# A change to a kernel

A Trainium2 kernel in raw Bass. Each change is traced through the code before it is run; then its result is given, and at the end why.

## The inputs

From the reference program:

~~~python
D_MODEL = 1024
BATCH = 1
SEQ = 512
DEPTH = 2
CHUNK = 64
N_META = 16
N_A_LAYERS = DEPTH // 2
N_B_LAYERS = DEPTH - N_A_LAYERS
D_RNN = 3 * D_MODEL // 2
N_LRU_BLOCKS = 16
LRU_BLOCK = D_RNN // N_LRU_BLOCKS
LRU_C = 8.0
CONV_A_WIDTH = 4
N_FOX_HEADS = 16
FOX_HEAD_DIM = D_MODEL // N_FOX_HEADS
Q_BLOCK = 128
D_FF = ((8 * D_MODEL // 3 + 255) // 256) * 256
CONV_F_WIDTH = 3
DN_ALPHA = (2 * DEPTH) ** 0.25
DN_BETA = (8 * DEPTH) ** -0.25
LN_EPS = 1e-5
HEAD_DIM = 64
NORM_EPS = 1e-6
D_FF_2 = 2752
A_HEADS = 6
A_WIDTH = 384
A_DECAY_LORA = 32
A_AAA_LORA = 32
A_GATE_LORA = 64
A_MV_LORA = 16
A_GN_EPS = 64e-5
A_SLAB = (384, 384, 384, 32, 32, 64)
A_IN = 1280
B_HEADS = 6
B_WIDTH = 384
B_KV_LATENT = 128
B_IDX_HEADS = 8
B_IDX_DIM = 64
B_TOPK_MAX = 256
B_QUERY_BLOCK = 128
B_SLAB = (384, 128, 512, 64, 8)
B_IN = 1096
C_HEADS = 4
C_WIDTH = 256
C_CHUNK = 128
C_ROPE_BASE = 10000.0
C_SLAB = (256, 256, 256, 256)
C_IN = 1024
D_MIX = 1024
N_IN = 3400
def setup_inputs(seed=0):
    out = dict(first_inputs(seed))
    for name, value in second_inputs(seed + 1).items():
        if name != "x":
            out[name + "_2"] = value
    return out
def setup_inputs(seed=0):
    import zlib
    import numpy as np
    out = dict(_drawn_inputs(seed))
    spreads = {}
    factors = {'a_b_r': 8.0,
     'a_b_i': 8.0,
     'f_conv_b': 3.07,
     'ffn1_norm_2': 3.091,
     'rwkv_w2_2': 2.676,
     'rwkv_a0_2': 2.773,
     'rwkv_k_k_2': 7.607,
     'rwkv_k_a_2': 4.726,
     'rwkv_ln_w_2': 5.591,
     'rwkv_ln_b_2': 8.0,
     'rwkv_vres_mu_2': 11.649,
     'rwkv_v0_2': 17.129,
     'dsa_kv_norm_2': 8.0,
     'ffn2_norm_2': 4.489,
     'final_norm_2': 7.888}
    for name, (base, spread) in spreads.items():
        noise = np.random.default_rng([zlib.crc32(name.encode()), seed]).standard_normal(out[name].shape)
        drawn = base * np.exp(spread * noise) if base else spread * noise
        out[name] = __import__('jax').numpy.asarray(drawn.astype(out[name].dtype))
    for name, factor in factors.items():
        out[name] = (out[name] * factor).astype(out[name].dtype)
    return out
~~~

## The kernel

This version passes the check below. Parts that the changes do not touch are left out, as marked.

~~~python
import concourse.bass as bass
from concourse import mybir
from contextlib import ExitStack, contextmanager
import math
import numpy as np
FP32 = mybir.dt.float32
FP32R = mybir.dt.float32r
ALU = mybir.AluOpType
ACT = mybir.ActivationFunctionType
AX = mybir.AxisListType
P = 128
D = 1024
# ... lines 13 to 30 left out
HD = 64
QB = 128
NEG = -1.0e30
SCALE = HD ** -0.5
class Span:
    def __init__(self, tokens):
        self.tokens = tokens
        self.banks = -(-tokens // 512)
        self.width = tokens // self.banks
    def psum(self, ps, bank, row=0, rows=P):
# ... lines 41 to 49 left out
        ins.then_inc(self.sem, 1)
        self.n += 1
        return ins
    def wait(self):
        self.eng.wait_ge(self.sem, self.base + self.n)
@contextmanager
def stage(nc, name, *signals):
    sems = {s: nc.alloc_semaphore(f"{name}_{s}") for s in signals}
    with nc.Block() as block:
        yield block, sems
    nc.clear_and_free_semaphores(list(sems.values()))
    nc.all_engine_barrier()
def vector_columns():
    cols, at = {}, 0
    def add(name, n):
        nonlocal at
        cols[name] = (at, n)
        at += n
    for k in range(4):
        add(f"a_conv_w{k}", N_RNN)
    for n in ("a_conv_b", "a_b_r", "a_b_i", "a_lambda"):
        add(n, N_RNN)
    for l in range(2):
# ... lines 73 to 102 left out
        self.ps = ctx.enter_context(nc.psum_tensor("psum", [P, 8, 512], FP32))
# ... lines 104 to 114 left out
def lru_stage(nc, m, d, following):
# ... lines 116 to 120 left out
    tokens = [f"x{k}_loaded" for k in range(KT)]
# ... lines 122 to 128 left out
    with stage(nc, "lru", "loaded0", "loaded1", "loaded2", "loaded3", "mix_loaded", "x_hi", "x_lo", "w_hi", *tokens, "vec_loaded", "const",
# ... lines 130 to 133 left out
        def _(sp):
# ... lines 135 to 142 left out
            for k in range(KT):
                sp.dma_start(m.x[:, k, :], d["x"][:, k, :]).then_inc(s[tokens[k]], 16)
# ... lines 145 to 175 left out
        def _(pe):
            def unit(u):
# ... lines 178 to 180 left out
                for h in range(2):
                    cols = slice(h * HALF, (h + 1) * HALF)
                    for k in range(KT):
                        w = slice(k * P, (k + 1) * P)
# ... lines 185 to 190 left out
            def mix(g):
# ... lines 192 to 194 left out
                for j in range(3):
                    for gate, (out, psum) in enumerate((("r_out", "r_psum"), ("i_out", "i_psum"))):
                        if 3 * g + j:
                            pe.wait_ge(s[out], 3 * g + j)
                        own, other = [slice((6 * gate + 2 * j + n) * P, (6 * gate + 2 * j + n + 1) * P) for n in range(2)]
                        t = 3 * g + j
                        for h in range(2):
                            cols = slice(h * HALF, (h + 1) * HALF)
# ... lines 203 to 222 left out
            for k in range(6):
                w = slice(k * P, (k + 1) * P)
# ... lines 225 to 229 left out
        def _(act):
            def split_hi(u):
# ... lines 232 to 234 left out
                w = slice(0, KT * P if u < U else following[u - U].shape[1])
# ... lines 236 to 303 left out
            for k in range(KT):
                act.wait_ge(s[tokens[k]], 16)
# ... lines 306 to 315 left out
            for g in range(G):
                for j in range(3):
# ... lines 318 to 322 left out
                    elif g == 0:
# ... lines 324 to 356 left out
        def _(dve):
            own = Own(dve, s["vec_own"])
            def split_lo(u):
                dve.wait_ge(s["w_hi"], u + 1)
                w = slice(0, KT * P if u < U else following[u - U].shape[1])
# ... lines 362 to 477 left out
class Rms:
    SIGNALS = ("x_hi", "x_lo", "squared", "summed", "sq_psum", "std_ready", "rstd_ready")
    def __init__(self, nc, m, s, x, gain, p, extra=0):
        self.nc, self.m, self.s, self.x, self.gain, self.p = nc, m, s, x, gain, p
        self.split = KT * p + extra
        self.half = slice(0, S1.width - META), slice(S1.width - META, SEQ)
# ... lines 484 to 522 left out
class Stream:
# ... lines 524 to 531 left out
    def place(self, u):
        w = slice(0, self.cols(u))
# ... lines 534 to 569 left out
    def multiply(self, pe, u, bank, x, k0, start, stop, ready=None, tiles=None, both_halves=None):
        pe.wait_ge(self.s["w_lo"], u + 1)
        (hi, lo), n = self.place(u), self.cols(u) // P
        tiles = tiles or (0, n)
        for k in range(*tiles):
            if ready:
                pe.wait_ge(ready[0], ready[1] + k + 1)
            w = slice(k * P, (k + 1) * P)
# ... lines 578 to 582 left out
        if tiles[1] == n:
            last.then_inc(self.s["unit_done"], 1)
class LayerNorm:
    SIGNALS = ("sum_psum", "sq_psum", "mean_ready", "mean_square", "var_ready", "std_ready", "rstd_ready", "centred",
               "scaled", "x_ready", "x_hi", "x_lo")
    def __init__(self, nc, m, s, name, l, split, halves=0, scaled=0, tiles=0):
# ... lines 589 to 591 left out
        self.halves, self.scaled, self.tiles = halves, scaled, tiles
        self.cols = [slice(h * S1.width, (h + 1) * S1.width) for h in range(2)]
# ... lines 594 to 634 left out
    def affine(self, act, h, k):
        n = self.tiles + KT * h + k + 1
# ... lines 637 to 643 left out
    def rest(self, dve, h, k):
        if self.split:
            dve.wait_ge(self.s["x_ready"], self.tiles + KT * h + k + 1)
# ... lines 647 to 722 left out
def chain_stage(nc, m, d, name, what, carried=False):
# ... lines 724 to 726 left out
    NO, NV, NR, GATE, TURN, INDEX, LOW = 15, 2, 10, 13, 9, 8, 9
    REST = FT2 - 1
    N = NO + NV + NR
# ... lines 730 to 732 left out
    C, IH = 3, 8
    ix = Dsa(m)
    heads = [(b, h) for b in (1, 2, 3) for h in range(IH)]
    PAIRS = len(heads) // 2
    half = lambda h: slice(HD * (h % 2), HD * (h % 2) + HD)
    inverse = [m.wide[:, c * SEQ:(c + 1) * SEQ] for c in range(C)]
    mv, mv_pad = m.wide[:, C * SEQ:(C + 1) * SEQ], m.acc
# ... lines 740 to 745 left out
    with stage(nc, name, *Stream.SIGNALS, *Rms.SIGNALS, "y_hi", "y_lo", "scaled", "silu_ready", "product", "hidden",
# ... lines 747 to 778 left out
        def _(pe):
# ... lines 780 to 791 left out
            def halves(rms):
                def piece(u, h, k):
                    (hi, lo), w = st.place(u), slice(k * P, (k + 1) * P)
# ... lines 795 to 838 left out
            def turn_values():
                pe.wait_ge(s["ss_read"], C)
# ... lines 841 to 847 left out
            def out_bank(part, t):
                if t >= 2:
                    pe.wait_ge(s["out_ready"], part.o + t - 1)
                elif part.o:
                    pe.wait_ge(s["out_ready"], part.o)
                return 6 + t % 2
            for part, rms in zip(parts, norm):
# ... lines 855 to 871 left out
                elif part.kind == "mix_out":
# ... lines 873 to 875 left out
                elif part.kind == "mix_in":
                    first_units(part, rms, (0, 1))
                    for u in range(2, N):
# ... lines 879 to 883 left out
                        elif SCORED <= u < SCORED + PAIRS:
                            for n in range(2):
                                score(2 * (u - SCORED) + n)
                        elif u == SUMMED:
# ... lines 888 to 890 left out
                        elif u == SUMMED + 2:
                            pe.wait_ge(s["ss_read"], 1)
                            head_sums(2)
                        elif u == TURNED:
# ... lines 895 to 898 left out
        def _(act):
# ... lines 900 to 939 left out
            elif parts[0].kind == "mix_out":
# ... lines 941 to 954 left out
            for part, rms, following in zip(parts, norm, follows):
# ... lines 956 to 963 left out
                if part.kind == "ffn":
                    st.split_hi(act, u + 4)
                    for t in range(FT2):
                        act.wait_ge(s["scaled"], part.h + t + 1)
                        mid, rows = m.mid[t % 2], slice(0, P if t < REST else HD)
# ... lines 969 to 978 left out
                elif part.kind == "mix_in":
                    for v in range(N):
# ... lines 981 to 1007 left out
                        if place_of[GATE + 1] + 4 <= v < place_of[GATE + 1] + 4 + C:
                            c = v - place_of[GATE + 1] - 4
                            act.wait_ge(s["shifted"], c + 2)
                            nc.scalar.activation(inverse[c], rwkv[:, C + c, :], ACT.Square,
                                                 scale=m.col(f"rwkv_k_k{part.layer}", c)).then_inc(s["sq_ready"], 1)
                    for c in range(C):
# ... lines 1014 to 1030 left out
        def _(dve):
# ... lines 1032 to 1101 left out
            elif parts[0].kind == "mix_out":
# ... lines 1103 to 1118 left out
            for part, rms, following in zip(parts, norm, follows):
# ... lines 1120 to 1129 left out
                if part.kind == "ffn":
                    st.split_lo(dve, u + 4)
                    for t in range(FT2):
# ... lines 1133 to 1136 left out
                        rows, gate, up = (slice(0, P), slice(0, P), bank + 1) if t < REST else (slice(0, HD), slice(HD, P), bank)
# ... lines 1138 to 1160 left out
                elif part.kind == "mix_in":
# ... lines 1162 to 1164 left out
                    for v, unit in enumerate(MIX_ORDER):
# ... lines 1166 to 1174 left out
                        elif unit >= NO:
# ... lines 1176 to 1225 left out
def attention_stage(nc, m, d, following):
    at = m.attend
    PAIRS, NQ, HALF = HEADS1 // 2, SEQ // QB, S1.width
    FIRST = [(q, h) for h in range(2) for q in range(4)]
    BANKS = (0, 1, 2, 4, 3, 5, 1, 0)
    halves = [slice(h * HALF, (h + 1) * HALF) for h in range(2)]
# ... lines 1232 to 1246 left out
    STEPS = PAIRS * NQ
    LAST, SMALL = NQ - 1, 2 * QB
    queries = lambda i: slice(META + i * QB, META + (i + 1) * QB)
# ... lines 1250 to 1259 left out
    scores = [m.ps[:, 2 + 2 * hh:4 + 2 * hh, :].rearrange("p b t -> p (b t)") for hh in range(2)]
# ... lines 1261 to 1267 left out
    with stage(nc, "attend", "loaded0", "loaded1", "loaded2", "loaded3", "bias0", "bias1", "c_stored",
# ... lines 1269 to 1308 left out
        def _(pe):
            def forget(h, k):
                w = slice(k * HEADS1, (k + 1) * HEADS1)
# ... lines 1312 to 1315 left out
            def piece(unit, h, k, bank):
                (hi, lo), w = place(unit), slice(k * P, (k + 1) * P)
# ... lines 1318 to 1349 left out
            def score(s):
# ... lines 1351 to 1360 left out
                for a, b in ((0, min(nk, 512)), (512, nk)):
                    if b <= a:
                        continue
                    for hh in range(2):
                        lo = 64 * hh
                        last = nc.tensor.matmul(scores[hh][:, a:b], qT[j][lo:lo + HD, queries(i)], kT[j][lo:lo + HD, a:b],
# ... lines 1367 to 1369 left out
            def score0(t):
                j = t % 2
                for hh in range(2):
                    lo = 64 * hh
                    nc.tensor.matmul(scores[hh][0:META, SMALL:SMALL + META], qT[j][lo:lo + HD, 0:META],
                                     kT[j][lo:lo + HD, 0:META], start=True, stop=False)
                for hh in range(2):
                    nc.tensor.matmul(scores[hh][0:META, SMALL:SMALL + META], m.ident[0:META, 0:META], m.causal[0:META, 0:META],
# ... lines 1378 to 1415 left out
            def weigh(s):
                t, i = s // NQ, s % NQ
                j, to = t % 2, slice(META, META + QB) if i == 0 else slice(0, QB)
# ... lines 1419 to 1444 left out
            for s in range(STEPS):
                t, i = s // NQ, s % NQ
                if s + 1 < STEPS:
# ... lines 1448 to 1485 left out
        def _(act):
# ... lines 1487 to 1518 left out
            def keep_turned(s, hh):
# ... lines 1520 to 1523 left out
                if i < LAST:
                    rest = slice(full, full + QB + (META if i == 0 else 0))
# ... lines 1526 to 1581 left out
            for s in range(STEPS):
# ... lines 1583 to 1605 left out
        def _(dve):
# ... lines 1607 to 1614 left out
            def stabilise(s):
# ... lines 1616 to 1619 left out
                for hh in range(2):
# ... lines 1621 to 1625 left out
                    nc.vector.tensor_tensor_reduce(out=logits(s, hh)[:, 0:nk], in0=scores[hh][:, 0:nk], in1=hidden(t, hh)[:, 0:nk],
                                                   scale=1.0, scalar=4.0 * NEG, op0=ALU.add, op1=ALU.max,
                                                   accum_out=peak(s, hh)).then_inc(s_["masked"], 1)
                if i == 0:
                    for hh in range(2):
                        nc.vector.tensor_tensor_reduce(out=logits0(t, hh), in0=scores[hh][0:META, SMALL:SMALL + META],
# ... lines 1632 to 1658 left out
            def finish(s):
                t, i = s // NQ, s % NQ
                cols = queries(i) if i else slice(0, META + QB)
# ... lines 1662 to 1715 left out
            for s in range(STEPS):
# ... lines 1717 to 1719 left out
                if s + 1 < STEPS:
# ... lines 1721 to 1723 left out
                if s + 1 < STEPS:
# ... lines 1725 to 1729 left out
            finish(STEPS - 1)
# ... lines 1731 to 1796 left out
def layer_stage(nc, m, d, l, following):
# ... lines 1798 to 1818 left out
    squares = [m.convs[:, j, :] for j in range(2)]
    total, squared = [m.rows[:, j, :] for j in range(2)]
    cols = [slice(h * HALF, (h + 1) * HALF) for h in range(2)]
    m.kept, m.kept_gate = m.kept_for[l]
    with stage(nc, f"layer{l}", *Stream.SIGNALS, *LayerNorm.SIGNALS, "preloaded", "half_done", "out_ready", "summed", "square",
# ... lines 1824 to 1844 left out
        def _(pe):
            def product(u, h, bank, src, k0, k, start, stop):
                hi, lo = st.place(u)
                w = slice(k * P, (k + 1) * P)
# ... lines 1849 to 1853 left out
            def multiply(u, bank, src, k0, start, stop, halves=(0, 1), tiles=None):
                pe.wait_ge(s["w_lo"], u + 1)
                n = st.cols(u) // P
                for k in range(*(tiles or (0, n))):
# ... lines 1858 to 1907 left out
        def _(act):
            def square(p, t, h=None):
# ... lines 1910 to 1914 left out
                nc.scalar.activation(view(squares[n % 2]), view(m.x[:, t, :]), ACT.Square).then_inc(s["square"], 1)
# ... lines 1916 to 1968 left out
        def _(dve):
            own = Own(dve, s["own"])
            def empty(p, t, h=None):
# ... lines 1972 to 1986 left out
                if t == 0:
                    nc.vector.tensor_copy(squared, squares[n % 2]).then_inc(s["squares_summed"], 1)
                else:
                    dve.wait_ge(s["squares_summed"], n - 1)
                    nc.vector.tensor_tensor(view(squared), view(squared), view(squares[n % 2]), ALU.add).then_inc(
# ... lines 1992 to 2074 left out
class Select:
# ... lines 2076 to 2079 left out
    def rounds(self, dve, count):
        for _ in range(count):
            i, r = self.n // self.ROUNDS, self.n % self.ROUNDS
            if i == len(self.BLOCKS):
                return
            score = self.w.score[self.BLOCKS[i]]
            if self.n:
                dve.wait_ge(self.s["marked"], self.n)
            self.nc.vector.max(self.w.top, score).then_inc(self.s["found"], 1)
            dve.wait_ge(self.s["found"], self.n + 1)
            self.nc.vector.match_replace(score, self.w.top, score, TAKEN).then_inc(self.s["marked"], 1)
            self.n += 1
            if r == self.ROUNDS - 1:
                dve.wait_ge(self.s["marked"], self.n)
                self.nc.vector.tensor_scalar(score, score, 0.5 * (HIDDEN + TAKEN), NEG, ALU.is_gt, ALU.mult).then_inc(
                    self.s["keys_ready"], 1)
# ... lines 2096 to 2100 left out
class Rwkv:
    def __init__(self, m):
        three = lambda ap: ap.rearrange("p (n t) -> p n t", t=SEQ)
        low, high, ring, wide, work = m.low, m.high, m.ring[:, :, :].rearrange("p a b -> p (a b)"), m.wide, m.work[:, :, :].rearrange("p a b -> p (a b)")
        N = 3 * SEQ
        at = lambda t, i: three(t[:, i:i + N])
        self.r, self.k, self.v = at(low, 0), at(low, N), at(low, 2 * N)
        self.lo = low[:, 3 * N:3 * N + SEQ]
        self.el = at(high, 0)
        self.logw, self.cum, self.prev = at(high, N), at(high, 2 * N), at(high, 3 * N)
        self.a, self.g, self.kk, self.neg = at(ring, 0), at(ring, N), at(ring, 2 * N), at(ring, 3 * N)
        self.sv = self.prev
        self.prod = [ring[:, 4 * N + j * SEQ:4 * N + (j + 1) * SEQ] for j in range(3)]
        self.bonus = self.inverse = at(wide, 0)
        self.mv = wide[:, N:N + SEQ]
        self.lo_w = wide[:, N + SEQ:N + SEQ + 768]
        S = 3 * P
        cut = lambda t, start, n: [t[:, start + i * S:start + (i + 1) * S] for i in range(n)]
        slots = (cut(high, N, 15) + cut(ring, 3 * N, 9) + cut(wide, N, 6) + cut(work, 0, 11)
                 + cut(m.y[:, :, :].rearrange("p a b -> p (a b)"), 0, 11) + cut(m.reset, 0, 1) + cut(low, 3 * N, 1))
        take = lambda n: [slots.pop(0) for _ in range(n)]
        self.M, self.N = take(4), take(4)
# ... lines 2123 to 2126 left out
        state = take(1)[0]
        self.state = [state[:, i * 3 * HD:(i + 1) * 3 * HD].rearrange("p (n v) -> p n v", v=HD) for i in range(2)]
def rwkv_prepare_stage(nc, m, layer, d):
    w = Rwkv(m)
    C, LW = 3, layer == 1
# ... lines 2132 to 2136 left out
    with stage(nc, f"rwkv_prep{layer}", "z_psum", "z_out", "cum_ready", "exp_out", "prod_ready", "bonus_psum", "v_saved", "own",
               "scaled") as (block, s):
        @block.tensor
        def _(pe):
            for c in range(C):
# ... lines 2142 to 2149 left out
            for c in range(C):
# ... lines 2151 to 2154 left out
        def _(act):
            for c in range(C):
                for n, (q, kind) in enumerate(opened):
# ... lines 2158 to 2160 left out
                    elif kind == "a":
                        ins = nc.scalar.activation(w.a[:, c, :], z_bank(c, q), ACT.Sigmoid, bias=col("a0", c))
                    elif kind == "v":
# ... lines 2164 to 2167 left out
            for c in range(C):
# ... lines 2169 to 2176 left out
        def _(dve):
            own = Own(dve, s["own"])
            for c in range(C):
                own.then(nc.vector.scalar_tensor_tensor(w.kk[:, c, :], w.k[:, c, :], col("k_k", c), w.inverse[:, c, :], ALU.mult,
                                                        ALU.mult))
            for c in range(C):
# ... lines 2183 to 2200 left out
            for c in range(C):
# ... lines 2202 to 2216 left out
def rwkv_recurrence_stage(nc, m, layer):
    w = Rwkv(m)
    H, C, STEPS, CHUNKS = 6, 3, 4, 8
    half = lambda i: slice(64 * (i % 2), 64 * (i % 2) + 64)
    cols = lambda h: slice(h * HD, (h + 1) * HD)
    six = lambda M: M.rearrange("p (h f) -> p h f", f=HD)
    three = lambda M: M.rearrange("p (n t) -> p n t", t=P)
    three64 = lambda M: M.rearrange("p (n f) -> p n f", f=HD)
    spread = lambda mask: mask.unsqueeze(1).broadcast_to([P, H, HD])
    spread2 = lambda mask: mask.unsqueeze(1).unsqueeze(1).broadcast_to([P, 2, C, HD])
    bank = lambda t, i: m.ps[:, 4 * (t % 2) + i, 0:C * P]
    split = lambda t, i, j=0: m.ps[:, 4 * (t % 2) + i:4 * (t % 2) + i + 2, j * C * HD:(j + 1) * C * HD]
    by_parity = lambda M: M.rearrange("p (n e f) -> p e n f", e=2, f=HD)
    by_bank = lambda ps: ps.rearrange("p e (n f) -> p e n f", f=HD)
    chunk = lambda x, h, t, c: x[half(h), h // 2, t * P + 64 * c:t * P + 64 * c + 64]
    pairs = [(h, c) for n in range(3) for h, c in ((2 * n, 0), (2 * n + 1, 1), (2 * n, 1), (2 * n + 1, 0))]
    blocks = [(h, c) for h in range(H) for c in range(2)]
    ident = lambda c: m.ident[half(c), half(c)]
    s_bank = lambda q: m.ps[:, 2 + q % 2, 0:C * HD].rearrange("p (n v) -> p n v", v=HD)
    ys_bank = lambda q: m.ps[:, 6 + q % 2, 0:C * HD].rearrange("p (n t) -> p n t", t=HD)
    of_chunk = lambda M, q: three64(M[q // 2])[:, 3 * (q % 2):3 * (q % 2) + 3, :]
    state = lambda q: of_chunk(w.N, 0) if q == 1 else w.state[q % 2]
    by_c = lambda x, t: x[:, :, t * P:(t + 1) * P].rearrange("p n (c i) -> p n c i", c=2)
    ends = lambda t: by_c(w.el, t)[:, :, :, 63:64]
    chunks_first = lambda x: x.rearrange("p n c i -> p c n i")
    with stage(nc, f"rwkv_rec{layer}", "v_turned", "b_turned", "k_turned", "a_turned", "tok_v", "tok_b", "tok_k", "tok_a",
               "ab_ba", "ab_out", "ak_rb", "rk", "low", "edges", "up", "one_added", "MAK", "MRB", "MRK", "g1", "h1", "z1", "g2",
               "h2", "z2", "g3", "z3", "t3", "q3", "z4", "t4", "q4", "z5", "g1_out", "h1_out", "z1_out", "g2_out", "h2_out",
               "z2_out", "g3_out", "z3_out", "t3_out", "q3_out", "z4_out", "t4_out", "q4_out", "z5_out", "x0", "x0_out",
               "u0", "u0_out", "w", "w_out", "scaled", "decays", "m_made", "m_out", "r_added", "n_out", "yv", "yv_out", "s_made",
               "s_out", "ys_made", "ys_out", *Select.SIGNALS) as (block, s):
        @block.gpsimd
        def _(pool):
            def masked(dst, src, mask):
                return nc.gpsimd.tensor_tensor(six(dst), six(src), spread(mask), ALU.mult)
            for lanes in ((0, 1), (2, 3)):
                for t in lanes:
                    if t >= 2:
                        pool.wait_ge(s["m_out"], t - 1)
                    nc.gpsimd.tensor_tensor(w.DE[t % 2].rearrange("p (c n f) -> p c n f", c=2, f=HD), spread2(m.eye64),
                                            chunks_first(ends(t)).broadcast_to([P, 2, C, HD]), ALU.mult).then_inc(
# ... lines 2258 to 2268 left out
        def _(pe):
# ... lines 2270 to 2283 left out
            def to_tokens(dst, src, t):
                for n in range(C):
                    last = nc.tensor.transpose(dst[:, n * P:(n + 1) * P], src[:, n, t * P:(t + 1) * P], m.ident[:, :])
                return last
            def tokens(t):
                if t >= 2:
                    pe.wait_ge(s["r_added"], t - 1)
                to_tokens(bank(t, 0), w.v, t).then_inc(s["v_turned"], 1)
                to_tokens(bank(t, 1), w.kk, t).then_inc(s["a_turned"], 1)
                if t >= 2:
                    pe.wait_ge(s["n_out"], t - 1)
                    pe.wait_ge(s["yv_out"], t - 1)
                pe.wait_ge(s["scaled"], t + 1)
                to_tokens(bank(t, 2), three(w.aE[t % 2]), 0).then_inc(s["b_turned"], 1)
                to_tokens(bank(t, 3), three(w.kE[t % 2]), 0).then_inc(s["k_turned"], 1)
            def scores(t):
                pe.wait_ge(s["tok_v"], t + 1)
                pe.wait_ge(s["tok_a"], t + 1)
                features(split(t, 0), w.kk, w.a, t)
                pe.wait_ge(s["tok_b"], t + 1)
                pe.wait_ge(s["tok_k"], t + 1)
                features(split(t, 2), w.a, w.kk, t).then_inc(s["ab_ba"], 1)
            def squares(t):
                j = t % 2
                pe.wait_ge(s["low"], t + 1)
                pe.wait_ge(s["up"], t + 1)
                product(bank(t, 2), w.HA[j], w.GA[j]).then_inc(s["g1"], 1)
                product(bank(t, 3), w.GA[j], w.HA[j]).then_inc(s["h1"], 1)
            def more_scores(t):
                pe.wait_ge(s["ab_out"], t + 1)
                features(split(t, 0), w.k, w.kk, t)
                features(split(t, 0, 1), w.a, w.r, t).then_inc(s["ak_rb"], 1)
            def last_scores(t):
                pe.wait_ge(s["MAK"], t + 1)
                pe.wait_ge(s["MRB"], t + 1)
                features(split(t, 0), w.k, w.r, t).then_inc(s["rk"], 1)
            def fourths(t):
                j = t % 2
                pe.wait_ge(s["g1_out"], t + 1)
                pe.wait_ge(s["h1_out"], t + 1)
                product(bank(t, 2), w.HB[j], w.GB[j]).then_inc(s["g2"], 1)
                product(bank(t, 3), w.GB[j], w.HB[j]).then_inc(s["h2"], 1)
            def first_sum(t):
                j = t % 2
                pe.wait_ge(s["one_added"], t + 1)
                pe.wait_ge(s["MRK"], t + 1)
                product(bank(t, 1), w.GB[j], w.ZA[j]).then_inc(s["z1"], 1)
            def eighths(t):
                j = t % 2
                pe.wait_ge(s["g2_out"], t + 1)
                pe.wait_ge(s["h2_out"], t + 1)
                product(bank(t, 2), w.HA[j], w.GA[j]).then_inc(s["g3"], 1)
                pe.wait_ge(s["z1_out"], t + 1)
                product(bank(t, 1), w.GA[j], w.ZB[j]).then_inc(s["z2"], 1)
            def inputs(t):
                pe.wait_ge(s["MRK"], t + 1)
                product(bank(t, 0), w.MAK[t % 2], w.tok_v[t % 2]).then_inc(s["x0"], 1)
            def sixteens(t):
                pe.wait_ge(s["g3_out"], t + 1)
                pe.wait_ge(s["z2_out"], t + 1)
                product(bank(t, 1), w.GB[t % 2], w.ZA[t % 2]).then_inc(s["z3"], 1)
            def across16(t):
                j = t % 2
                pe.wait_ge(s["edges"], t + 1)
                pe.wait_ge(s["z3_out"], t + 1)
                flip(bank(t, 2), w.ZB[j]).then_inc(s["t3"], 1)
                product(bank(t, 3), w.E1[j], w.ZB[j]).then_inc(s["q3"], 1)
            def thirties(t):
                j = t % 2
                pe.wait_ge(s["t3_out"], t + 1)
                pe.wait_ge(s["q3_out"], t + 1)
                product(bank(t, 1), w.HA[j], w.HB[j]).then_inc(s["z4"], 1)
            def across32(t):
                j = t % 2
                pe.wait_ge(s["z4_out"], t + 1)
                flip(bank(t, 2), w.ZA[j]).then_inc(s["t4"], 1)
                product(bank(t, 3), w.E2[j], w.ZA[j]).then_inc(s["q4"], 1)
            def sixties(t):
                j = t % 2
                pe.wait_ge(s["t4_out"], t + 1)
                pe.wait_ge(s["q4_out"], t + 1)
                product(bank(t, 1), w.HA[j], w.HB[j]).then_inc(s["z5"], 1)
# ... lines 2366 to 2371 left out
            def solutions(t):
                j = t % 2
                pe.wait_ge(s["z5_out"], t + 1)
                pe.wait_ge(s["x0_out"], t + 1)
                product(bank(t, 2), w.ZB[j], w.X0[j]).then_inc(s["u0"], 1)
                product(bank(t, 0), w.ZB[j], w.tok_a[j]).then_inc(s["w"], 1)
            def transitions(t):
                j = t % 2
                pe.wait_ge(s["w_out"], t + 1)
                by_chunk(split(t, 0), (w.W[j], w.tok_b[j]))
                by_chunk(split(t, 0, 1), (w.W[j], w.MRB[j])).then_inc(s["m_made"], 1)
                pe.wait_ge(s["u0_out"], t + 1)
                by_chunk(split(t, 2), (w.tok_k[j], w.tok_v[j]), (w.tok_b[j], w.U0[j]))
                by_chunk(split(t, 2, 1), (w.tok_v[j], w.MRK[j]), (w.U0[j], w.MRB[j])).then_inc(s["yv"], 1)
            def next_state(q):
                if q >= 2:
                    pe.wait_ge(s["s_out"], q - 1)
                for h in range(H):
                    last = nc.tensor.matmul(s_bank(q)[half(h), h // 2, :], of_chunk(w.M, q)[half(h), h // 2, :],
                                            state(q)[half(h), h // 2, :], start=True, stop=True)
                last.then_inc(s["s_made"], 1)
            def state_to_out(q):
                t, c = q // 2, q % 2
                if q >= 3:
                    pe.wait_ge(s["ys_out"], q - 2)
                elif q == 1:
                    pe.wait_ge(s["yv_out"], STEPS)
                for h in range(H):
                    last = nc.tensor.matmul(ys_bank(q)[half(h), h // 2, :], state(q)[half(h), h // 2, :], chunk(w.r, h, t, c),
                                            start=True, stop=True)
                last.then_inc(s["ys_made"], 1)
            for lanes in ((0, 1), (2, 3)):
                for t in lanes:
                    tokens(t)
                for t in lanes:
                    scores(t)
                for t in lanes:
                    squares(t)
                for t in lanes:
                    more_scores(t)
                for t in lanes:
                    fourths(t)
                for t in lanes:
                    last_scores(t)
                for t in lanes:
                    first_sum(t)
                for t in lanes:
                    eighths(t)
                for t in lanes:
                    inputs(t)
                for t in lanes:
                    sixteens(t)
                for t in lanes:
                    across16(t)
                for t in lanes:
                    thirties(t)
                for t in lanes:
                    across32(t)
                for t in lanes:
                    sixties(t)
                for t in lanes:
                    solutions(t)
                for t in lanes:
                    transitions(t)
            pe.wait_ge(s["n_out"], STEPS)
            pe.wait_ge(s["r_added"], STEPS)
            for q in range(1, CHUNKS):
                if q + 1 < CHUNKS:
                    next_state(q)
                else:
                    pe.wait_ge(s["s_out"], q - 1)
                state_to_out(q)
        @block.scalar
        def _(act):
            def take(dst, src, made, out, t):
                act.wait_ge(s[made], t + 1)
                nc.scalar.copy(dst, src).then_inc(s[out], 1)
            for lanes in ((0, 1), (2, 3)):
                for t in lanes:
                    if t >= 2:
                        act.wait_ge(s["yv"], t - 1)
                    take(w.tok_v[t % 2], bank(t, 0), "v_turned", "tok_v", t)
                    take(w.tok_a[t % 2], bank(t, 1), "a_turned", "tok_a", t)
# ... lines 2455 to 2485 left out
                for t in lanes:
                    take(w.N[t].rearrange("p (c n f) -> p c n f", c=2, f=HD), by_bank(split(t, 2)), "yv", "n_out", t)
                    take(chunks_first(by_c(w.v, t)), by_bank(split(t, 2, 1)), "yv", "yv_out", t)
        @block.vector
        def _(dve):
            select = Select(nc, m, s)
            def masked(dst, src, mask):
                return nc.vector.tensor_tensor(by_parity(dst), by_bank(src), spread2(mask), ALU.mult)
            def added(dst, old, t, made, out):
                dve.wait_ge(s[made], t + 1)
                nc.vector.tensor_tensor(dst, bank(t, 1), old, ALU.add).then_inc(s[out], 1)
            def decayed(t):
                if t >= 2:
                    dve.wait_ge(s["k_turned"], t - 1)
                for dst, src in ((w.aE, w.a), (w.kE, w.k)):
                    last = nc.vector.tensor_tensor(dst[t % 2].rearrange("p (n c i) -> p n c i", c=2, i=HD), by_c(src, t),
                                                   ends(t).broadcast_to([P, C, 2, HD]), ALU.mult)
                last.then_inc(s["scaled"], 1)
            for t in (0, 1):
                decayed(t)
            select.rounds(dve, 3)
            for lanes in ((0, 1), (2, 3)):
                for t in lanes:
                    dve.wait_ge(s["ab_ba"], t + 1)
                    masked(w.GA[t % 2], split(t, 0), m.low16).then_inc(s["low"], 1)
                    masked(w.HA[t % 2], split(t, 2), m.up16).then_inc(s["up"], 1)
                select.rounds(dve, 2)
                for t in lanes:
                    dve.wait_ge(s["ak_rb"], t + 1)
# ... lines 2515 to 2518 left out
                select.rounds(dve, 2)
# ... lines 2520 to 2522 left out
                select.rounds(dve, 2)
                for t in lanes:
                    dve.wait_ge(s["one_added"], t + 1)
                    added(w.ZB[t % 2], w.ZA[t % 2], t, "z1", "z1_out")
                if 0 in lanes:
                    for t in (2, 3):
                        decayed(t)
                select.rounds(dve, 2)
                for t in lanes:
                    dve.wait_ge(s["z1_out"], t + 1)
                    added(w.ZA[t % 2], w.ZB[t % 2], t, "z2", "z2_out")
                select.rounds(dve, 2)
                for t in lanes:
                    dve.wait_ge(s["z2_out"], t + 1)
                    added(w.ZB[t % 2], w.ZA[t % 2], t, "z3", "z3_out")
                select.rounds(dve, 2)
                for t in lanes:
                    dve.wait_ge(s["z3_out"], t + 1)
                    added(w.ZA[t % 2], w.ZB[t % 2], t, "z4", "z4_out")
                select.rounds(dve, 2)
                for t in lanes:
                    dve.wait_ge(s["z4_out"], t + 1)
                    added(w.ZB[t % 2], w.ZA[t % 2], t, "z5", "z5_out")
                select.rounds(dve, 3)
                for t in lanes:
                    dve.wait_ge(s["m_made"], t + 1)
                    dve.wait_ge(s["decays"], t + 1)
                    nc.vector.tensor_tensor(w.M[t].rearrange("p (c n f) -> p c n f", c=2, f=HD), by_bank(split(t, 0)),
                                            w.DE[t % 2].rearrange("p (c n f) -> p c n f", c=2, f=HD), ALU.add).then_inc(
                        s["m_out"], 1)
                    r = chunks_first(by_c(w.r, t))
                    nc.vector.tensor_tensor(r, r, by_bank(split(t, 0, 1)), ALU.add).then_inc(s["r_added"], 1)
                if 0 in lanes:
                    select.rounds(dve, 5)
            dve.wait_ge(s["yv_out"], STEPS)
            dve.wait_ge(s["n_out"], STEPS)
            for q in range(1, CHUNKS):
                t, now = q // 2, slice(64 * q, 64 * q + 64)
                if q + 1 < CHUNKS:
                    dve.wait_ge(s["s_made"], q)
                    nc.vector.tensor_tensor(state(q + 1), s_bank(q), of_chunk(w.N, q), ALU.add).then_inc(s["s_out"], 1)
                dve.wait_ge(s["ys_made"], q)
                nc.vector.tensor_tensor(w.v[:, :, now], w.v[:, :, now], ys_bank(q), ALU.add).then_inc(s["ys_out"], 1)
                select.rounds(dve, 1)
            select.rounds(dve, 3 * Select.ROUNDS)
class Late:
    def __init__(self, m):
        ring = m.ring[:, :, :].rearrange("p a b -> p (a b)")
        slot = lambda t, i: t[:, i * SEQ:(i + 1) * SEQ]
        self.qlat = m.low[:, 0:6 * SEQ].rearrange("p (n t) -> p n t", t=SEQ)
        self.olat = m.high[:, 0:6 * SEQ].rearrange("p (n t) -> p n t", t=SEQ)
        self.logits = [slot(m.high, 6 + j) for j in range(4)]
        self.probT = [slot(m.high, 10 + j) for j in range(2)]
        self.c_tok = slot(m.high, 12).rearrange("p (n f) -> p n f", f=P)
        self.c_square = slot(m.high, 13)
        self.both = m.wide[:, 6 * SEQ:6 * SEQ + 768]
        self.up, self.down = self.both[:, 0:384], self.both[:, 384:768]
        self.centred = [slot(ring, c) for c in range(3)]
        self.squares = [m.work[:, c, 0:SEQ] for c in range(3)]
# ... lines 2582 to 2587 left out
def mixers_end_stage(nc, m, layer, d):
    w, e = Rwkv(m), Late(m)
    C, H, NB, NK = 3, 6, SEQ // QB, SEQ // P
    NT = SEQ // P
    half = lambda h: slice(64 * (h % 2), 64 * (h % 2) + 64)
# ... lines 2593 to 2599 left out
    NA, NR = len(dsa), len(ret)
# ... lines 2601 to 2605 left out
    N, SB, LB = len(stream), 3, 4
# ... lines 2607 to 2611 left out
    with stage(nc, f"mixers_end{layer}", "w_loaded", "const_loaded", "ahead_loaded", "ahead_hi", "ahead_lo", "mean_psum", "centred", "f_squared", "f_sums", "f_root",
# ... lines 2613 to 2626 left out
        def _(pe):
# ... lines 2628 to 2661 left out
            def transpose(u):
# ... lines 2663 to 2666 left out
                else:
                    pe.wait_ge(s["normed"], C)
# ... lines 2669 to 2694 left out
            for c in range(C):
# ... lines 2696 to 2710 left out
            for c in range(C):
                pe.wait_ge(s["f_squared"], c + 1)
                last = sums(m.ps[:, 5, 4 + 2 * NT * c:4 + 2 * NT * (c + 1)], e.squares[c])
            last.then_inc(s["f_sums"], 1)
            pe.wait_ge(s["c_factor"], 1)
            pe.wait_ge(s["centred"], C)
# ... lines 2717 to 2735 left out
            for c in range(C):
# ... lines 2737 to 2740 left out
            for i, (kind, u) in enumerate(stream):
                if i < R0:
                    continue
                if i > R0 and i + SB - 1 < N:
# ... lines 2745 to 2758 left out
                elif u == RET_FIRST:
                    pe.wait_ge(s["y_factor"], 1)
                    spread(m.ps[:, 7, :], e.y_factor[:, 0:2 * NT]).then_inc(s["y_spread"], 1)
                elif u == RET_SECOND:
                    pe.wait_ge(s["y_normed"], 1)
                    spread(m.ps[:, 7, :], e.y_factor[:, 2 * NT:4 * NT]).then_inc(s["y_spread"], 1)
                elif u == NA - 2:
# ... lines 2766 to 2768 left out
                elif u == NA - 1:
                    pe.wait_ge(s["evicted"], N)
# ... lines 2771 to 2776 left out
        def _(act):
# ... lines 2778 to 2793 left out
            for c in range(C):
                act.wait_ge(s["centred"], c + 1)
                nc.scalar.activation(e.squares[c], e.centred[c], ACT.Square).then_inc(s["f_squared"], 1)
# ... lines 2797 to 2802 left out
            nc.scalar.activation(e.factor, m.ps[:, 5, 4:4 + 2 * NT * C], ACT.Sqrt, scale=1.0 / HD, bias=m.eps[:, 2:3]).then_inc(
# ... lines 2804 to 2809 left out
            for u, (b, h) in enumerate(dsa):
# ... lines 2811 to 2822 left out
                elif u == ALL_RET:
                    keep_retained(1)
                elif u == RET_SUMS:
# ... lines 2826 to 2831 left out
        def _(pool):
            for c in range(C):
# ... lines 2834 to 2841 left out
        def _(dve):
# ... lines 2843 to 2861 left out
            def negate(i):
                if i < N and stream[i][0] == "dsa":
# ... lines 2864 to 2875 left out
            for c in range(C):
# ... lines 2877 to 2891 left out
            for c in range(C):
# ... lines 2893 to 2897 left out
            for i, (kind, u) in enumerate(stream):
                if i < R0:
                    continue
                if i + 1 < N:
# ... lines 2902 to 2920 left out
                elif u == RET_FIRST:
                    to_retained_out(0)
                elif u == RET_SECOND:
                    to_retained_out(1)
                elif u == NA - 1:
# ... lines 2926 to 2974 left out
def layout(a):
# ... lines 2976 to 3036 left out
    for n in range(N_LRU):
        at = slice(n % 4 * LRU, (n % 4 + 1) * LRU)
        mix[n // 4, 0, at, at], mix[n // 4, 1, at, at] = a["a_w_r"][0, n], a["a_w_i"][0, n]
    twice = [np.r_[128:192, 128:192], np.r_[256:288, 256:288, 96:128, 96:128], np.r_[192:256, 192:256]]
    A["lru_mix"] = np.stack([np.concatenate([mix[n, q, rows, to * P:(to + 1) * P] for q in range(2) for to in range(3)
                                             for rows in (slice(to * P, (to + 1) * P), twice[to])], axis=1) for n in range(4)])
# ... lines 3043 to 3064 left out
def kernel(**inputs):
    import concourse.bacc as bacc
    from concourse.bass_utils import run_bass_kernel_spmd
    a = {k: np.asarray(v) for k, v in inputs.items()}
# ... lines 3069 to 3074 left out
~~~

## The check

Each version is built for the chip and then run in the instruction-level simulator with its race detector on. The run must end, and the outputs must be finite and agree with the reference within bounds. A version can fail by a data race, a semaphore race, a deadlock, NaN or inf, wrong values, a read of memory that it has not written, or a refusal by the build. The simulator fills memory that was never written with NaN and refuses most reads of bytes that still belong to an earlier tile.

## Change 1, to the kernel above

~~~diff
--- before.py
+++ after.py
@@ -58,7 +58,6 @@
     with nc.Block() as block:
         yield block, sems
     nc.clear_and_free_semaphores(list(sems.values()))
-    nc.all_engine_barrier()
 def vector_columns():
     cols, at = {}, 0
     def add(name, n):
~~~

### Trace

1. The diff has one hunk. In `stage`, the line `nc.all_engine_barrier()` after `nc.clear_and_free_semaphores(list(sems.values()))` goes away. No tile, bank, shape or index changes. The touched objects are the semaphores of every stage (`lru`, the `chain_stage` ones, `attend`, `layer{l}`, `rwkv_prep{layer}`, `rwkv_rec{layer}`, `mixers_end{layer}`), since all of those use `stage`.

2. What remains of a stage, in order: `sems = {s: nc.alloc_semaphore(...)}`, then `with nc.Block() as block: yield block, sems`, then the clear and free. The allocation is a build-time act and emits nothing visible. The clear is an instruction or a group of them on some engine. The free returns the numbers, so a later `alloc_semaphore` can hand them out again.

3. Must numbers be reused? The Trainium skill's overview gives 256 hardware semaphores per NeuronCore. `rwkv_rec` names roughly a hundred signals: about 28 from "v_turned" to "z5", 14 of the form "..._out" up to "z5_out", some 20 more, and `Select.SIGNALS`. It takes a `layer`, as `rwkv_prep{layer}` and `mixers_end{layer}` do. `lru` has four loaded, three splits, eight tokens (KT = D/128 = 8) and more. `attend`, `layer{l}` and the chain stages add dozens each. Freed numbers therefore come back in later stages, and the list freed last is available at the very next stage.

4. Question: are data accesses between stages left unordered? The removed barrier stood after the block, and the lines inside `stage` show the clear following the block. For the clear to be legal in the passing code, every engine must already have passed its last wait on these semaphores. No other printed line supplies that, so the close of `nc.Block()` must synchronise the engines. Its code is not printed. With such a join, the SBUF and PSUM accesses of stage n stay ahead of those of stage n+1, and data order does not depend on the removed line.

5. Question: what orders the clear against the next stage's first increment? Take `rwkv_prep{layer}` followed by a stage that reuses its numbers. One engine, call it X, executes the clear after the block's join. The other four have left the join and hold no wait on X's clear. The skill's architecture page states that each engine has its own instruction stream and program counter and synchronizes only through semaphores. Engine Y can start the next stage's body at once.

6. First trip by hand, with `rwkv_rec` as the next stage. On vector, `decayed(0)` has t = 0, so the guard `if t >= 2: dve.wait_ge(s["k_turned"], t - 1)` is skipped. Two `tensor_tensor` run and `last.then_inc(s["scaled"], 1)` takes the reused number from 0 to 1. On tensor, `tokens(0)` also waits for nothing first: `to_tokens(bank(t, 0), w.v, t).then_inc(s["v_turned"], 1)`. If X's clear lands after either increment, the value returns to 0. If it lands before, the value is 1. Nothing selects between them.

7. The opposite edge is a stale count. If `scaled` reuses a number that ended the previous stage at 4, then `pe.wait_ge(s["scaled"], t + 1)` with t = 0 can pass before the clear, on the old stage's increments. That is a wait that different increments can meet. `b_turned` would then transpose `w.aE[0]` while vector may still be writing it, a consequent data race.

8. A middle stage behaves alike. In a stage opening with loads, as in `lru`, `sp.dma_start(m.x[:, k, :], ...).then_inc(s[tokens[k]], 16)` pairs with `act.wait_ge(s[tokens[k]], 16)`. A late clear of that number erases part of the 16 and the wait never ends. `lru` may itself be first, with nothing cleared before it; other stages that load have the same form. After the last stage no body follows, so the missing barrier matters little there.

9. Could something else close the gap? Entry to the next `nc.Block()` might hold a join, or `clear_and_free_semaphores` might contain one. Neither body is printed. Within `stage`, the only printed line giving all engines an order after the clear was the removed one.

10. Weighing: data order survives through the block's close. The clear is unordered with the other engines' first increments and waits of the next stage on reused numbers, at every stage boundary and on every schedule. A lost increment causing a hang, or early data use, is only possible and comes later than the detector's view of the unordered clear. The forecast is a semaphore race, with doubt only over a hidden join at block entry or in the clear.

Verdict before the run: it fails with a semaphore race (chance of passing: 12 in 100).

### Result

The version failed with a semaphore race.

~~~text
SemaphoreRace: SP (I-2508) increments semaphore 100:layer0_loaded0 from 0 to 16 but is not ordered after Pool (I-2504), which cleared it: on hardware the increment may land before that and be discarded.
~~~

## Why change 1 failed

Another version passed the same check. Against the failing version (the hunks that bear on the fault; 5 others are left out):

~~~diff
--- before.py
+++ after.py
@@ -58,6 +58,7 @@
     with nc.Block() as block:
         yield block, sems
     nc.clear_and_free_semaphores(list(sems.values()))
+    nc.all_engine_barrier()
 def vector_columns():
     cols, at = {}, 0
     def add(name, n):
~~~

The change deletes `nc.all_engine_barrier()`, which stood after `nc.clear_and_free_semaphores(list(sems.values()))` in `stage`. The clear is executed by one engine; the message shows it as Pool (I-2504). The numbers are then free, and the next stage's `alloc_semaphore` can take them again. Here number 100 became `layer0_loaded0`, a load counter of the stage opened as `stage(nc, f"layer{l}", ...)`. SP issues I-2508, the increment of 16, and nothing makes SP wait for Pool's clear. The rule comes from the message: an increment must be ordered after the clear, or it may land earlier and be discarded. The architecture page supplies the ground: engines have their own instruction streams and synchronize only through semaphores.

The first hunk puts the barrier back, so every engine passes it only after the clear. That cures the fault rather than silencing the check. The other five hunks are not printed; the heading of the diff sets them apart from those that bear on the fault.

A chip could be harmed (not run): if the 16 is wiped, a wait on `layer0_loaded0` would never be met and the kernel would hang. How often the clear would really land that late is not shown.

The trace in hindsight. The forecast was right. Steps 5 and 8 decided it: one engine clears, the others go on, and an increment of 16 can be erased. Step 3's count is false: `rwkv_rec` names 65 signals plus `Select.SIGNALS`, not roughly a hundred, and 33 of them, not 28, run from "v_turned" to "z5". Reuse rested on that count and on the freed list; the message settles reuse by naming number 100 as both cleared and incremented. Step 4 inferred the join at the block's close from unprinted code, and step 9 left open a hidden join at block entry or inside the clear. The result settles step 9: no such join orders SP after Pool. It does not prove step 4's join. Step 7's stale count and its data race are not shown by the message; the passing version has the barrier, which orders the clear before every later wait.

To carry over. When a barrier after a semaphore clear is removed, check whether the numbers are allocated again and whether each engine's first increment in the next stage is still ordered after the engine that clears.
